# A change to a kernel

A Trainium2 kernel in Tile. Each change is traced through the code before it is run; then its result is given, and at the end why.

## The inputs

From the reference program:

~~~python
D_MODEL = 2048
BATCH = 1
SEQ = 256
DEPTH = 1
N_MEM = 256
EPS = 1e-5
D_MIX = D_MODEL
D_A = D_MIX // 2
D_B = D_MIX - D_A
CHUNK = 128
A_GROUPS = 8
A_GROUP_DIM = D_A // A_GROUPS
HEAD_DIM = 64
B_Q_HEADS = D_B // HEAD_DIM
B_KV_HEADS = 2
B_GROUP = B_Q_HEADS // B_KV_HEADS
WINDOW = 128
BLOCK = 128
X_HEADS = 4
X_HEAD_DIM = D_MODEL // X_HEADS
D_FF = 5632
IN_COLS = 2 * D_A + D_B + 2 * B_KV_HEADS * HEAD_DIM
NEG = -1e30
kernel_name = "hybrid_sgu_swa_sink_macaron_layer"
_drawn_inputs = setup_inputs
def setup_inputs(seed: int = 0) -> dict:
    key = jax.random.key(seed)
    ks = jax.random.split(key, 32)
    L, D, F = DEPTH, D_MODEL, D_FF
    def nrm(k, shape, scale):
        return jax.random.normal(k, shape, dtype=jnp.float32) * scale
    def gain(k, shape):
        return 1.0 + 0.05 * jax.random.normal(k, shape, dtype=jnp.float32)
    return {
        "x": nrm(ks[0], (BATCH, SEQ, D), 1.0),
        "mem": nrm(ks[1], (BATCH, N_MEM, D), 1.0),
        "g_ffn1": gain(ks[2], (L, D)),
        "w1_gate": nrm(ks[3], (L, D, F), D ** -0.5),
        "w1_up": nrm(ks[4], (L, D, F), D ** -0.5),
        "w1_down": nrm(ks[5], (L, F, D), F ** -0.5),
        "g_mix": gain(ks[6], (L, D)),
        "w_in": nrm(ks[7], (L, D, IN_COLS), D ** -0.5),
        "g_v": gain(ks[8], (L, D_A)),
        "w_s": nrm(ks[9], (L, A_GROUPS, CHUNK, CHUNK), 0.5 * CHUNK ** -0.5),
        "b_s": 1.0 + 0.1 * jax.random.normal(ks[10], (L, A_GROUPS, CHUNK), dtype=jnp.float32),
        "sinks": nrm(ks[11], (L, B_Q_HEADS), 0.5),
        "g_a_out": gain(ks[12], (L, D_A)),
        "g_b_out": gain(ks[13], (L, D_B)),
        "w_out": nrm(ks[14], (L, D_MIX, D), D_MIX ** -0.5),
        "g_x": gain(ks[15], (L, D)),
        "g_mem": gain(ks[16], (L, D)),
        "w_xq": nrm(ks[17], (L, D, D), D ** -0.5),
        "w_xkv": nrm(ks[18], (L, D, 2 * D), D ** -0.5),
        "w_xo": nrm(ks[19], (L, D, D), D ** -0.5),
        "g_ffn2": gain(ks[20], (L, D)),
        "w2_gate": nrm(ks[21], (L, D, F), D ** -0.5),
        "w2_up": nrm(ks[22], (L, D, F), D ** -0.5),
        "w2_down": nrm(ks[23], (L, F, D), F ** -0.5),
        "g_final": gain(ks[24], (D,)),
    }
def setup_inputs(seed=0):
    import zlib
    import numpy as np
    out = dict(_drawn_inputs(seed))
    spreads = {}
    factors = {'g_v': 7.448, 'sinks': 4.316, 'g_x': 8.0, 'g_mem': 8.0, 'g_ffn2': 3.952}
    for name, (base, spread) in spreads.items():
        noise = np.random.default_rng([zlib.crc32(name.encode()), seed]).standard_normal(out[name].shape)
        drawn = base * np.exp(spread * noise) if base else spread * noise
        out[name] = __import__('jax').numpy.asarray(drawn.astype(out[name].dtype))
    for name, factor in factors.items():
        out[name] = (out[name] * factor).astype(out[name].dtype)
    return out
~~~

## The kernel

This version passes the check below. Parts that the changes do not touch are left out, as marked.

~~~python
from contextlib import ExitStack
import concourse.bass as bass
import concourse.tile as tile
from concourse import mybir
from concourse.masks import make_identity
from concourse._compat import with_exitstack
F32 = mybir.dt.float32
F32R = mybir.dt.float32r
AF = mybir.ActivationFunctionType
ALU = mybir.AluOpType
AX = mybir.AxisListType
P = 128
T = 256
TB = 2
D = 2048
DA = 1024
EPS = 1e-5
WARM = 9
NEG = -1e30
NG = D // 512
G_FFN1, G_MIX, G_X, G_MEM, G_FFN2, G_Y, B_S = 0, 16, 32, 48, 64, 80, 96
N_SMALL = 104
@with_exitstack
def layer_kernel(
# ... lines 25 to 39 stand in the diff
    w_out: bass.AP,
# ... lines 41 to 55 stand in the diff
    acc = ctx.enter_context(tc.tile_pool(name="acc", bufs=4, space=bass.MemoryType.PSUM))
    trp = ctx.enter_context(tc.tile_pool(name="trp", bufs=4, space=bass.MemoryType.PSUM))
    uid = [0]
    def nm(s):
        uid[0] += 1
        return f"{s}_{uid[0]}"
    def m4(s):
        return mid.tile([P, 1024], F32, tag="m4", name=nm(s))
    def s2(s):
        return tmp.tile([P, 512], F32, tag="s2", name=nm(s))
    def bank(s):
        return trp.tile([P, 512], F32, tag="tr", name=nm(s))
    warm = const.tile([P, P], F32, name="warm")
    nc.vector.memset(warm, 0.0)
    nc.scalar.copy(tiny.tile([P, 1], F32, tag="warmed", name="warmed"), warm[:, :1])
    wps = bank("warm")
    for i in range(WARM):
        nc.tensor.matmul(wps[:, :P], warm, warm, start=True, stop=True)
    ident = const.tile([P, P], F32, name="ident")
    make_identity(nc, ident)
    sm = const.tile([P, N_SMALL], F32, name="sm")
# ... lines 77 to 79 left out
    mhalf = const.tile([P, 2], F32, name="mhalf")
# ... lines 81 to 83 left out
    nc.gpsimd.affine_select(
        out=band[:, :P], in_=band[:, :P], compare_op=ALU.is_gt, fill=NEG,
        base=0, pattern=[[1, P]], channel_multiplier=-1,
    )
    nc.gpsimd.affine_select(
        out=band[:, P:], in_=band[:, P:], compare_op=ALU.is_ge, fill=NEG,
        base=0, pattern=[[-1, P]], channel_multiplier=1,
    )
    h = const.tile([P, TB, D], F32, name="h")
    def rstd_of(parts, n, width, nt=TB):
        ss = tiny.tile([P, nt], F32, tag="ss", name=nm("ss"))
        if n > 1:
            nc.vector.tensor_reduce(out=ss, in_=parts, axis=AX.X, op=ALU.add)
        else:
            ss = parts.rearrange("p t n -> p (t n)")
        ms = tiny.tile([P, nt], F32, tag="ms", name=nm("ms"))
        nc.vector.tensor_scalar(ms, ss, 1.0 / width, EPS, op0=ALU.mult, op1=ALU.add)
        rs = tiny.tile([P, nt], F32, tag="rs", name=nm("rs"), bufs=8)
        nc.gpsimd.tensor_tensor(rs, ms, mhalf[:, :nt], ALU.pow)
        return rs
# ... lines 104 to 113 stand in the diff
            out=lo, in0=src, scalar=g, in1=hi.bitcast(F32), op0=ALU.mult, op1=ALU.subtract
        )
    def split(hi, lo, src):
        nc.scalar.copy(hi, src)
        nc.vector.tensor_tensor(lo, src, hi.bitcast(F32), ALU.subtract)
# ... lines 119 to 253 stand in the diff
        src = pkv[tb][:, :P].rearrange("p (g d) -> p g d", g=2)
        for dup in range(2):
            nc.vector.tensor_scalar_mul(k2[:, :, dup, :], src, rs2[:, tb:tb + 1])
        v2 = const.tile([P, P], F32, name=f"vv{tb}")
        nc.vector.tensor_scalar_mul(v2, pkv[tb][:, P:256], rs2[:, tb:tb + 1])
        kd.append(k2)
        vv.append(v2)
    kT = s2("kT").rearrange("p (g t) -> p g t", g=2)
    pk = bank("kTp")
    for g in range(2):
        for tb in range(TB):
            nc.tensor.transpose(
                pk[:, (g * TB + tb) * P:(g * TB + tb + 1) * P],
                kd[tb][:, g, :, :].rearrange("p a d -> p (a d)"), ident,
            )
# ... lines 269 to 280 stand in the diff
            for i in range(2):
                for tb in range(TB):
                    col = (j * 4 + c + i) * P
                    nc.tensor.transpose(
                        pt[:, (i * TB + tb) * P:(i * TB + tb + 1) * P],
                        qs[tb][:, col:col + P], ident,
# ... lines 287 to 293 stand in the diff
    nc.gpsimd.affine_select(
        out=wsv, in_=wsv, compare_op=ALU.is_ge, fill=0.0,
        base=0, pattern=[[0, 8], [1, P]], channel_multiplier=-1,
    )
    gv = m4("gv")
# ... lines 299 to 311 stand in the diff
            out=v[tb], in0=v[tb], scalar=rsv[:, tb:tb + 1], in1=gv, op0=ALU.mult, op1=ALU.mult
# ... lines 313 to 338 stand in the diff
        ns = n + 1
        per = 4 // ns
        span = P * ns
        for half in range(2):
            po = bank("wop")
            den = tiny.tile([P, 8], F32, tag="den", name=nm("den"))
            esk = tiny.tile([P, 8], F32, tag="esk", name=nm("esk"))
            for q0 in [b + par for par in range(2) for b in range(0, 8, 2 * per)]:
                hs = slice(q0, q0 + 2 * per - 1, 2)
                ps = bank("sc")
                pv = ps.rearrange("p (a s) -> p a s", a=per)
                for a in range(per):
                    hd = half * 8 + q0 + 2 * a
                    r = (hd % 2) * 64
                    nc.tensor.matmul(
                        pv[:, a, :],
                        qT[hd // 8][r:r + 64, (hd // 2) % 4, n * P:(n + 1) * P],
                        kT[r:r + 64, hd // 8, T - span if n else 0:T if n else P],
                        start=True, stop=True,
                    )
                sc = s2("scs")
                sv = sc.rearrange("p (a s) -> p a s", a=per)
# ... lines 361 to 377 left out
                for a in range(per):
                    for b in range(ns):
                        at = (a * ns + b) * P
                        nc.tensor.transpose(
                            pt[:, at:at + P], sv[:, a, b * P:(b + 1) * P], ident
                        )
                pts = s2("pTs")
                nc.vector.tensor_copy(pts, pt)
                for a in range(per):
                    for b in range(ns):
                        at = (a * ns + b) * P
                        nc.tensor.matmul(
                            po[:, (q0 + 2 * a) * 64:(q0 + 2 * a + 1) * 64],
                            pts[:, at:at + P],
                            vv[b][:, half * 64:(half + 1) * 64],
                            start=b == 0, stop=b == ns - 1,
                        )
            nc.scalar.activation(esk, esk, AF.Exp)
            nc.vector.tensor_tensor(den, den, esk, ALU.add)
            nc.vector.reciprocal(den, den)
            nc.vector.tensor_tensor(
                yb[n][:, half * 512:(half + 1) * 512].rearrange("p (a d) -> p a d", a=8),
                po.rearrange("p (a d) -> p a d", a=8),
# ... lines 401 to 437 stand in the diff
            ps = bank(s)
# ... lines 439 to 471 stand in the diff
        for tb in range(TB):
            passes = [(q[:, k, tb * P:(tb + 1) * P], m[:, k, :])
                      for k in range(4) for q, m in ((qh, kh), (qh, kl), (ql, kh))]
            products(pv[:, tb, :], passes)
        mx = tiny.tile([P, TB], F32, tag="xmx", name=nm("xmx"))
        nc.vector.tensor_reduce(out=mx, in_=pv, axis=AX.X, op=ALU.max)
        nc.vector.tensor_scalar_mul(mx, mx, -XS)
        pr = s2("pr").rearrange("p (b m) -> p b m", b=2)
        den = tiny.tile([P, TB], F32, tag="xden", name=nm("xden"))
        for tb in range(TB):
            nc.scalar.activation(
                pr[:, tb, :], pv[:, tb, :], AF.Exp, bias=mx[:, tb:tb + 1], scale=XS,
# ... lines 484 to 486 left out
        for tb in range(TB):
            nc.vector.tensor_scalar_mul(pr[:, tb, :], pr[:, tb, :], den[:, tb:tb + 1])
        pt = bank("xpT")
        ptv = pt.rearrange("p (b t) -> p b t", b=2)
        for b in range(2):
            for tb in range(TB):
                nc.tensor.transpose(
                    ptv[:, b, tb * P:(tb + 1) * P], pr[:, tb, b * P:(b + 1) * P], ident
                )
        ph, pl = [
            tmp.tile([P, 512], F32R, tag="s2", name=nm("xpTs")).rearrange("p (b t) -> p b t", b=2)
            for _ in range(2)
# ... lines 499 to 523 stand in the diff
        nc.gpsimd.dma_start(g, rows[1:2, j * 1024:(j + 1) * 1024].to_broadcast([P, 1024]))
        gf.append(g)
    partsf = [tiny.tile([P, NG], F32, tag="partsf", name=nm("partsf")) for _ in range(TB)]
    hg = [[None] * NG for _ in range(TB)]
    def on_final(j, tb):
        hb = h[:, tb, j * 512:(j + 1) * 512]
        square_into(partsf[tb][:, j:j + 1], hb, 512)
        hg[tb][j] = s2("hg")
# ... lines 532 to 538 stand in the diff
            o = hg[tb][i]
            if i == 1 or i > tb + 2:
                nc.scalar.activation(o, o, AF.Copy, scale=rsf)
            else:
                nc.vector.tensor_scalar_mul(o, o, rsf)
            nc.sync.dma_start(out[tb * P:(tb + 1) * P, i * 512:(i + 1) * 512], o)
def kernel(**inputs):
    import numpy as np
    import concourse.bacc as bacc
    from concourse.bass_utils import run_bass_kernel_spmd
    a = {k: np.asarray(v) for k, v in inputs.items()}
    def cols(g):
        return g.reshape(-1, P).T
    x = a["x"].reshape(T, D)
    mem = a["mem"].reshape(T, D)
    g_y = np.concatenate([a["g_a_out"][0], a["g_b_out"][0]])
    small = np.concatenate(
        [cols(a["g_ffn1"][0]), cols(a["g_mix"][0]), cols(a["g_x"][0]), cols(a["g_mem"][0]),
         cols(a["g_ffn2"][0]), cols(g_y), a["b_s"][0].T], axis=1,
    )
    rows = np.zeros((2, D), a["g_final"].dtype)
    rows[0, :DA] = a["g_v"][0]
# ... lines 561 to 567 stand in the diff
        "rows": rows,
# ... lines 569 to 587 stand in the diff
    ]
    args.append(nc.dram_tensor("out", (T, D), F32, kind="ExternalOutput").ap())
    with tile.TileContext(nc) as tc:
        layer_kernel(tc, *args)
    r = run_bass_kernel_spmd(nc, [arrays], core_ids=[0])
    return r.results[0]["out"].reshape(1, T, D)
~~~

## The check

Each version is built for the chip and then run in the instruction-level simulator with its race detector on. The run must end, and the outputs must be finite and agree with the reference within bounds. A version can fail by a data race, a semaphore race, a deadlock, NaN or inf, wrong values, a read of memory that it has not written, or a refusal by the build. The simulator fills memory that was never written with NaN and refuses most reads of bytes that still belong to an earlier tile. Tile gives a tile its slot at its first write; tiles of one tag take their slots in the order in which the code first writes them, while other ready work may be reordered; a deadlock over slots is found when the kernel is built.

## Change 1, to the kernel above

~~~diff
--- before.py
+++ after.py
@@ -25,15 +25,13 @@
     ctx: ExitStack,
     tc: tile.TileContext,
     x: bass.AP,
-    xT: bass.AP,
     mem: bass.AP,
     memT: bass.AP,
     small: bass.AP,
     rows: bass.AP,
     sinks: bass.AP,
     wsT: bass.AP,
-    w1_gate: bass.AP,
-    w1_up: bass.AP,
+    w1_gu: bass.AP,
     w1_down: bass.AP,
     w_in: bass.AP,
     w_in_kv: bass.AP,
@@ -41,15 +39,14 @@
     w_xq: bass.AP,
     w_xkv: bass.AP,
     w_xo: bass.AP,
-    w2_gate: bass.AP,
-    w2_up: bass.AP,
+    w2_gu: bass.AP,
     w2_down: bass.AP,
     out: bass.AP,
 ):
     nc = tc.nc
     const = ctx.enter_context(tc.tile_pool(name="const", bufs=1))
     stream = ctx.enter_context(tc.tile_pool(name="stream", bufs=2))
-    tp = ctx.enter_context(tc.tile_pool(name="tp", bufs=8))
+    fp = ctx.enter_context(tc.tile_pool(name="fp", bufs=5))
     mid = ctx.enter_context(tc.tile_pool(name="mid", bufs=12))
     tmp = ctx.enter_context(tc.tile_pool(name="tmp", bufs=8))
     tiny = ctx.enter_context(tc.tile_pool(name="tiny", bufs=4))
@@ -104,10 +101,6 @@
     def square_into(parts_ap, src, width):
         junk = s2("junk")
         nc.scalar.activation(junk[:, :width], src, AF.Square, accum_out=parts_ap)
-    def pair(s):
-        hi = tp.tile([P, 4, T], F32R, tag="hi", name=nm(s + "h"))
-        lo = tp.tile([P, 4, T], F32R, tag="lo", name=nm(s + "l"))
-        return hi, lo
     def split_scaled(hi, lo, src, g):
         nc.scalar.activation(hi, src, AF.Copy, scale=g)
         nc.vector.scalar_tensor_tensor(
@@ -119,135 +112,348 @@
     def products(o, passes):
         for i, (a, b) in enumerate(passes):
             nc.tensor.matmul(o, a, b, start=i == 0, stop=i == len(passes) - 1)
-    def group_from_rows(s, src, gcol=None, into=None):
-        if into is None:
-            hi, lo = pair(s)
+    NAMES = {
+        "N": ("A11", "A21", "A12", "A22"),
+        "C": ("A11", "A12", "A21", "A22", "S3", "S5"),
+        "S": ("A11", "A22", "A12", "S3", "S1", "S2", "S4"),
+    }
+    LAID = {
+        "N": ((0, 0), (0, 1), (1, 0), (1, 1)),
+        "C": ((0, 0), (1, 0), (0, 1), (1, 1)),
+        "S": ((0, 1), (0, 0), (1, 1), (1, 0)),
+    }
+    class Pair:
+        def __init__(self, s, kind, slot=None):
+            self.kind = kind
+            slot = slot or ("S" if kind == "S" else "C")
+            n, bufs = (7, 3) if slot == "S" else (6, 5)
+            hi = fp.tile([P, n, P], F32R, tag="h" + slot, name=nm(s + "h"), bufs=bufs)
+            lo = fp.tile([P, n, P], F32R, tag="l" + slot, name=nm(s + "l"), bufs=bufs)
+            k = len(NAMES[kind])
+            self.hi, self.lo = hi[:, :k, :], lo[:, :k, :]
+        def __getitem__(self, name):
+            i = NAMES[self.kind].index(name)
+            return self.hi[:, i, :], self.lo[:, i, :]
+    def fill_sums(s, p, raw):
+        f = s2(s + "f").rearrange("p (k t) -> p k t", k=4)
+        if p.kind == "C":
+            f = f[:, :2, :]
+            nc.vector.tensor_tensor(f, raw[:, 0:2, :], raw[:, 2:4, :], ALU.subtract)
+            split(p.hi[:, :4, :], p.lo[:, :4, :], raw)
+            split(p.hi[:, 4:, :], p.lo[:, 4:, :], f)
         else:
-            hi, lo = [into(s).rearrange("p (k t) -> p k t", k=4) for _ in range(2)]
-        for half in range(2):
-            ps = bank(s)
-            pv = ps.rearrange("p (k t) -> p k t", k=2)
-            for i in range(2):
+            nc.vector.tensor_tensor(
+                f[:, 0:2, :], raw[:, 0:1, :].to_broadcast([P, 2, P]), raw[:, 1:3, :], ALU.subtract
+            )
+            split(p.hi[:, :3, :], p.lo[:, :3, :], raw[:, 1:, :])
+            nc.vector.tensor_tensor(f[:, 2, :], raw[:, 1, :], f[:, 1, :], ALU.subtract)
+            nc.vector.tensor_tensor(f[:, 3, :], raw[:, 3, :], f[:, 2, :], ALU.subtract)
+            split(p.hi[:, 3:, :], p.lo[:, 3:, :], f)
+    def transposed(s, kind, src):
+        ps = bank(s).rearrange("p (k t) -> p k t", k=4)
+        for i, (k, tb) in enumerate(LAID[kind]):
+            nc.tensor.transpose(ps[:, i, :], src(tb, k), ident)
+        return ps
+    def row_tile(kind, v, k):
+        return v[:, k::2, :] if kind == "C" else v[:, 2 * k:2 * k + 2, :]
+    def pair_from_rows(s, kind, src, gcol, slot=None):
+        ps = transposed(s, kind, src)
+        p = Pair(s, kind, slot)
+        if kind == "N":
+            for k in range(2):
+                g = sm[:, gcol + k:gcol + k + 1]
+                split_scaled(row_tile("N", p.hi, k), row_tile("N", p.lo, k), row_tile("N", ps, k), g)
+            return p
+        raw = s2(s + "r").rearrange("p (k t) -> p k t", k=4)
+        for k in range(2):
+            g = sm[:, gcol + k:gcol + k + 1]
+            nc.scalar.activation(row_tile(kind, raw, k), row_tile(kind, ps, k), AF.Copy, scale=g)
+        fill_sums(s, p, raw)
+        return p
+    def pair_from_dram(s, srcT, i, gcol):
+        raw = s2(s + "r").rearrange("p (k t) -> p k t", k=2)
+        nc.sync.dma_start(raw, srcT[i * T:(i + 1) * T, :].rearrange("(k p) t -> p k t", p=P))
+        p = Pair(s, "N", KINDS[i])
+        for k in range(2):
+            c = gcol + 2 * i + k
+            v = raw[:, k, :].rearrange("p (b t) -> p b t", b=2)
+            split_scaled(row_tile("N", p.hi, k), row_tile("N", p.lo, k), v, sm[:, c:c + 1])
+        return p
+    SLOT = {"B12": 0, "B11": 1, "B22": 2, "B21": 3}
+    PLAIN = (
+        ("11", ("A11", "B11"), ("A12", "B21")),
+        ("22", ("A21", "B12"), ("A22", "B22")),
+        ("12", ("A11", "B12"), ("A12", "B22")),
+        ("21", ("A21", "B11"), ("A22", "B21")),
+    )
+    MIXED = (
+        ("P2", ("A11", "B11"), ("A12", "B21")),
+        ("Q5", ("A21", "B12"), ("A22", "B22")),
+        ("Q3", ("S3", "B12"), ("S5", "B22")),
+        ("Q4", ("A21", "B11"), ("A22", "B21")),
+    )
+    SEVEN = (
+        ("P1", ("A11", "B11")),
+        ("P2", ("A12", "B21")),
+        ("Q3", ("S4", "B22")),
+        ("Q5", ("S1", "T1")),
+        ("Q7", ("S3", "T3")),
+        ("Q6", ("S2", "T2")),
+        ("Q4", ("A22", "T4")),
+    )
+    PRODUCTS = {"N": PLAIN, "C": MIXED, "S": SEVEN}
+    class Unit:
+        def __init__(self, s, kinds):
+            self.s = s
+            self.kinds = kinds
+            self.left = {}
+            for kind in kinds:
+                for name, *terms in PRODUCTS[kind]:
+                    self.left[name] = self.left.get(name, 0) + 3 * len(terms)
+            self.begun = set()
+            self.banks = {}
+        def __getitem__(self, name):
+            return self.banks[name]
+        def mm(self, name, a, b):
+            if name not in self.banks:
+                pool, tag = (trp, "tr") if name in ("P1", "Q6", "Q7") else (acc, "acc")
+                self.banks[name] = pool.tile([P, 512], F32, tag=tag, name=nm(self.s + name))
+            (ah, al), (bh, bl) = a, b
+            for x, y in ((ah, bh), (al, bh), (ah, bl)):
+                self.left[name] -= 1
+                nc.tensor.matmul(
+                    self.banks[name], x, y, start=name not in self.begun, stop=self.left[name] == 0
+                )
+                self.begun.add(name)
+        def chunk(self, w, p, pieces=False):
+            s = self.s
+            raw = stream.tile([P, 4, 512], F32, tag="raw", name=nm(s + "w"), bufs=3)
+            wh = stream.tile([P, 4, 512], F32R, tag="wh", name=nm(s + "wh"))
+            wl = stream.tile([P, 4, 512], F32R, tag="wl", name=nm(s + "wl"))
+            b = {}
+            if p.kind == "S":
+                nc.sync.dma_start(raw, w)
+                t = stream.tile([P, 4, 512], F32, tag="t", name=nm(s + "t"), bufs=1)
+                th = stream.tile([P, 4, 512], F32R, tag="th", name=nm(s + "th"), bufs=1)
+                tl = stream.tile([P, 4, 512], F32R, tag="tl", name=nm(s + "tl"), bufs=1)
+                split(wh[:, 1:, :], wl[:, 1:, :], raw[:, 1:, :])
+                nc.vector.tensor_tensor(
+                    t[:, 0:2, :], raw[:, 1:3, :], raw[:, 0:1, :].to_broadcast([P, 2, 512]), ALU.add
+                )
+                nc.vector.tensor_tensor(t[:, 2, :], t[:, 0, :], raw[:, 2, :], ALU.add)
+                nc.vector.tensor_tensor(t[:, 3, :], t[:, 2, :], raw[:, 3, :], ALU.add)
+                split(th, tl, t)
+                for i, name in enumerate(("T1", "T3", "T2", "T4")):
+                    b[name] = th[:, i, :], tl[:, i, :]
+            elif pieces:
+                for i in (1, 3, 0, 2):
+                    nc.sync.dma_start(raw[:, i, :], w[:, i, :])
+                    split(wh[:, i, :], wl[:, i, :], raw[:, i, :])
+            else:
+                nc.sync.dma_start(raw, w)
+                split(wh, wl, raw)
+            for name, i in SLOT.items():
+                b[name] = wh[:, i, :], wl[:, i, :]
+            for name, *terms in PRODUCTS[p.kind]:
+                for an, bn in terms:
+                    self.mm(name, p[an], b[bn])
+    BLOCKS = (("11", 0, 0), ("22", 1, 1), ("12", 0, 1), ("21", 1, 0))
+    def unit(s, w, cb, pairs):
+        u = Unit(s, [p.kind for p in pairs])
+        for i, p in enumerate(pairs):
+            u.chunk(w[i, cb], p)
+        return {(tb, j): u[name] for name, tb, j in BLOCKS}
+    def narrow_unit(s, w, pairs):
+        ps = [acc.tile([P, 512], F32, tag="acc", name=nm(s)) for _ in range(TB)]
+        for c in range(2):
+            raw = stream.tile([P, 8, 256], F32, tag="raw", name=nm(s + "w"), bufs=3)
+            wh = stream.tile([P, 8, 256], F32R, tag="wh", name=nm(s + "wh"))
+            wl = stream.tile([P, 8, 256], F32R, tag="wl", name=nm(s + "wl"))
+            nc.sync.dma_start(raw, w[c, 0])
+            split(wh, wl, raw)
+            for k in range(8):
+                p = pairs[(c * 8 + k) // 2]
                 for tb in range(TB):
-                    nc.tensor.transpose(
-                        pv[:, i, tb * P:(tb + 1) * P], src(tb, 2 * half + i), ident
-                    )
-            k0 = 2 * half
-            if gcol is None:
-                split(hi[:, k0:k0 + 2, :], lo[:, k0:k0 + 2, :], pv)
-            else:
-                for i in range(2):
-                    g = sm[:, gcol + k0 + i:gcol + k0 + i + 1]
-                    split_scaled(hi[:, k0 + i, :], lo[:, k0 + i, :], pv[:, i, :], g)
-        return hi, lo
-    def group_from_dram(s, srcT, gi, gcol):
-        raw = m4(s + "r").rearrange("p (k t) -> p k t", k=4)
-        hi, lo = pair(s)
-        def fill(k0, n):
-            r = gi * 512 + k0 * P
-            nc.sync.dma_start(
-                raw[:, k0:k0 + n, :],
-                srcT[r:r + n * P, :].rearrange("(k p) t -> p k t", p=P),
-            )
-            for k in range(k0, k0 + n):
-                c = gcol + gi * 4 + k
-                split_scaled(hi[:, k, :], lo[:, k, :], raw[:, k, :], sm[:, c:c + 1])
-        return (hi, lo), fill
-    def unit(s, w, cb, groups, order=None, r0=0, fills=None, apart=False):
-        kt = w.shape[3]
-        ncol = w.shape[4]
-        n = len(groups) * 4 // kt
-        ps = [acc.tile([P, 512], F32, tag="acc", name=nm(s)) for _ in range(TB)]
-        for at, ci in enumerate(range(n) if order is None else order):
-            raw = stream.tile([P, kt, ncol], F32, tag="raw", name=nm(s + "w"), bufs=3)
-            wh = stream.tile([P, kt, ncol], F32R, tag="wh", name=nm(s + "wh"))
-            wl = stream.tile([P, kt, ncol], F32R, tag="wl", name=nm(s + "wl"))
-            step = kt if fills is None else 1 if at == 0 else 2
-            for k in range(0, kt, step):
-                ks = slice(k, k + step)
-                if fills is not None:
-                    fills[ci](k, step)
-                nc.sync.dma_start(raw[:, ks, :], w[r0 + ci, cb, :, ks, :])
-                split(wh[:, ks, :], wl[:, ks, :], raw[:, ks, :])
-            steps = [(k, tb) for k in range(kt) for tb in range(TB)]
-            if apart and at == n - 1:
-                steps.sort(key=lambda step: step[1])
-            for k, tb in steps:
-                hi, lo = groups[(ci * kt + k) // 4]
-                kg = k % 4
-                sl = slice(tb * P, (tb + 1) * P)
-                o = ps[tb][:, :ncol]
-                first = at == 0 and k == 0
-                last = at == n - 1 and k == kt - 1
-                nc.tensor.matmul(o, hi[:, kg, sl], wh[:, k, :], start=first, stop=False)
-                nc.tensor.matmul(o, hi[:, kg, sl], wl[:, k, :], start=False, stop=False)
-                nc.tensor.matmul(o, lo[:, kg, sl], wh[:, k, :], start=False, stop=last)
+                    hi, lo = p[f"A{tb + 1}{k % 2 + 1}"]
+                    for i, (x, y) in enumerate(((hi, wh), (lo, wh), (hi, wl))):
+                        nc.tensor.matmul(
+                            ps[tb][:, :256], x, y[:, k, :],
+                            start=c + k + i == 0, stop=c == 1 and k == 7 and i == 2,
+                        )
         return ps
-    def ffn(s, groups, rs, wg, wu, wd, on_block, fills=None, apart=False):
-        for p0, p1 in ((0, 4), (4, 8), (8, 11)):
-            acts = []
-            for c in range(p0, p1):
-                pg = unit(s + "g", wg, c, groups, fills=None if c else fills)
-                pu = unit(s + "u", wu, c, groups)
-                if callable(rs):
-                    rs = rs()
-                sg = [s2("sg") for _ in range(TB)]
-                for tb in range(TB):
-                    nc.scalar.activation(sg[tb], pg[tb], AF.Silu, scale=rs[:, tb:tb + 1])
-                for tb in range(TB):
-                    nc.vector.scalar_tensor_tensor(
-                        out=sg[tb], in0=pu[tb], scalar=rs[:, tb:tb + 1], in1=sg[tb],
-                        op0=ALU.mult, op1=ALU.mult,
-                    )
-                acts.append(
-                    group_from_rows(s + "a", lambda tb, i: sg[tb][:, i * P:(i + 1) * P])
+    def mixed_unit(s, w, cb, pairs, early, pre=None, first=False):
+        u = Unit(s, [p.kind for p in pairs] if pre is None else KINDS)
+        last = max(i for i, k in enumerate(u.kinds) if k == "S")
+        for i in range(len(u.kinds)):
+            if pre is not None:
+                pre(i)
+            u.chunk(w[i, cb], pairs[i], pieces=first and i < 2)
+            if i == last:
+                early(u)
+        return u
+    KINDS = "CCSCSCSC"
+    KINDS_D = "CCSCSCSC" + "CCSCCSC" + "CCSCCSC"
+    def early_of(s):
+        got = {}
+        def early(u):
+            p1, v, z = s2(s + "p1"), s2(s + "v"), s2(s + "z")
+            nc.scalar.copy(p1, u["P1"])
+            nc.vector.tensor_tensor(v, u["Q6"], p1, ALU.subtract)
+            nc.vector.tensor_tensor(z, u["Q7"], v, ALU.add)
+            got.update(p1=p1, v=v, z=z)
+        return got, early
+    def add_early(s, c, j0):
+        def early(u):
+            p1, v, z = s2(s + "p1"), s2(s + "v"), s2(s + "z")
+            hb = [[h[:, tb, (j0 + j) * 512:(j0 + j + 1) * 512] for j in range(2)] for tb in range(TB)]
+            nc.scalar.activation(p1, u["P1"], AF.Copy, scale=c)
+            nc.vector.scalar_tensor_tensor(
+                out=v, in0=u["Q6"], scalar=c, in1=p1, op0=ALU.mult, op1=ALU.subtract
+            )
+            nc.vector.scalar_tensor_tensor(
+                out=z, in0=u["Q7"], scalar=c, in1=v, op0=ALU.mult, op1=ALU.add
+            )
+            nc.vector.tensor_tensor(hb[0][0], hb[0][0], p1, ALU.add)
+            nc.vector.tensor_tensor(hb[0][1], hb[0][1], v, ALU.add)
+            nc.vector.tensor_tensor(hb[1][1], hb[1][1], z, ALU.add)
+            nc.vector.tensor_tensor(hb[1][0], hb[1][0], z, ALU.subtract)
+        return early
+    def add_late(u, c, j0, on_block=None):
+        for name, tb, j in (("P2", 0, 0), ("Q5", 1, 1), ("Q5", 0, 1), ("Q3", 0, 1), ("Q4", 1, 0)):
+            hb = h[:, tb, (j0 + j) * 512:(j0 + j + 1) * 512]
+            nc.vector.scalar_tensor_tensor(
+                out=hb, in0=u[name], scalar=c, in1=hb, op0=ALU.mult, op1=ALU.add
+            )
+            if on_block is not None and (name, tb) != ("Q5", 0):
+                on_block(j0 + j, tb)
+    def ffn(s, n1, rs, wgu, wd, on_block, pre=None):
+        acts = []
+        for c in range(11):
+            got, early = early_of(s + "g")
+            u = mixed_unit(s + "g", wgu, c, n1, early, pre=None if c else pre, first=pre is not None and c == 0)
+            if callable(rs):
+                rs = rs()
+            c12, c22 = s2(s + "u"), s2(s + "u")
+            p1, v, z = got["p1"], got["v"], got["z"]
+            nc.vector.tensor_tensor(p1, u["P2"], p1, ALU.add)
+            nc.scalar.activation(p1, p1, AF.Silu, scale=rs[:, 0:1])
+            nc.vector.tensor_tensor(c22, u["Q5"], z, ALU.add)
+            nc.vector.tensor_tensor(v, u["Q5"], v, ALU.add)
+            nc.vector.tensor_tensor(c12, u["Q3"], v, ALU.add)
+            nc.vector.tensor_tensor(z, u["Q4"], z, ALU.subtract)
+            nc.scalar.activation(z, z, AF.Silu, scale=rs[:, 1:2])
+            for tb, (up, sg) in enumerate(((c12, p1), (c22, z))):
+                nc.vector.scalar_tensor_tensor(
+                    out=up, in0=up, scalar=rs[:, tb:tb + 1], in1=sg, op0=ALU.mult, op1=ALU.mult
                 )
-            for j in range(NG):
-                pd = unit(s + "d", wd, j, acts, r0=p0, apart=apart and j == NG - 1)
-                for tb in range(TB):
-                    hb = h[:, tb, j * 512:(j + 1) * 512]
-                    nc.vector.scalar_tensor_tensor(
-                        out=hb, in0=pd[tb], scalar=0.5, in1=hb, op0=ALU.mult, op1=ALU.add
-                    )
-                    if p1 == 11:
-                        on_block(j, tb)
-    def next_norm(s, gcol):
+            rows_ = (c12, c22)
+            a = m4(s + "a").rearrange("p (q k t) -> p q k t", q=2, k=4)
+            for q in range(2):
+                ps = transposed(
+                    s + "a", KINDS_D[2 * c + q],
+                    lambda tb, k: rows_[tb][:, (2 * q + k) * P:(2 * q + k + 1) * P],
+                )
+                nc.scalar.copy(a[:, q], ps)
+                acts.append(a[:, q])
+        spans = ((0, 8), (8, 15), (15, 22))
+        pairs = [None] * 22
+        for half, parts in ((0, (0,)), (1, (0, 1)), (0, (1, 2)), (1, (2,))):
+            idx = [i for q in parts for i in range(*spans[q])]
+            u = Unit(s + "d", [KINDS_D[i] for i in idx])
+            last = max(i for i in idx if KINDS_D[i] == "S")
+            for i in idx:
+                if pairs[i] is None:
+                    pairs[i] = Pair(s + "a", KINDS_D[i])
+                    fill_sums(s + "a", pairs[i], acts[i])
+                u.chunk(wd[i, half], pairs[i])
+                if i == last:
+                    add_early(s + "d", 0.5, 2 * half)(u)
+            add_late(u, 0.5, 2 * half, on_block if 2 in parts else None)
+    def next_norm(s, gcol, kinds=None):
         parts = tiny.tile([P, TB, NG], F32, tag="parts", name=nm("parts"))
-        groups = [None] * NG
+        pairs = [None] * 8
+        done = [0] * NG
+        st = {}
         def on_block(j, tb):
             square_into(parts[:, tb, j:j + 1], h[:, tb, j * 512:(j + 1) * 512], 512)
-            if tb < TB - 1:
+            done[j] += 1
+            if kinds is None:
+                if done[j] == TB:
+                    make(j, lambda tb, c: h[:, tb, c:c + P])
                 return
-            groups[j] = group_from_rows(
-                s,
-                lambda tb, i: h[:, tb, j * 512 + i * P:j * 512 + (i + 1) * P],
-                gcol + 4 * j,
-            )
-        return parts, groups, on_block
-    made = [group_from_dram("n1", xT, gi, G_FFN1) for gi in range(NG)]
-    n1 = [m[0] for m in made]
-    def rs1():
-        parts1 = tiny.tile([P, TB, NG], F32, tag="parts", name=nm("parts"))
+            if j < 2:
+                if done[0] + done[1] < 2 * TB:
+                    return
+                st["est"] = rstd_of(parts[:, :, :2], 2, 1024)
+                for i in range(2):
+                    scaled(i)
+            elif done[j] == TB:
+                scaled(j)
+        def scaled(j):
+            r = [s2(s + "s") for _ in range(TB)]
+            for tb in range(TB):
+                nc.scalar.activation(
+                    r[tb], h[:, tb, j * 512:(j + 1) * 512], AF.Copy, scale=st["est"][:, tb:tb + 1]
+                )
+            make(j, lambda tb, c: r[tb][:, c - j * 512:c - j * 512 + P])
+        def make(j, src):
+            for i in (2 * j, 2 * j + 1):
+                pairs[i] = pair_from_rows(
+                    s, "N" if kinds is None else kinds[i],
+                    lambda tb, k: src(tb, (2 * i + k) * P), gcol + 2 * i, KINDS[i],
+                )
+        def rs():
+            if kinds is None:
+                return rstd_of(parts, NG, D)
+            return rstd_left(parts, st["est"])
+        return pairs, on_block, rs
+    def rstd_left(parts, est):
+        ss = tiny.tile([P, TB], F32, tag="ss", name=nm("ss"))
+        nc.vector.tensor_reduce(out=ss, in_=parts, axis=AX.X, op=ALU.add)
+        ms = tiny.tile([P, TB], F32, tag="ms", name=nm("ms"))
+        nc.vector.tensor_scalar(ms, ss, 1.0 / D, EPS, op0=ALU.mult, op1=ALU.add)
+        nc.vector.tensor_tensor(ms, ms, est, ALU.mult)
+        nc.vector.tensor_tensor(ms, ms, est, ALU.mult)
+        rs = tiny.tile([P, TB], F32, tag="rs", name=nm("rs"), bufs=8)
+        nc.gpsimd.tensor_tensor(rs, ms, mhalf, ALU.pow)
+        return rs
+    n1 = [None] * 8
+    parts1 = tiny.tile([P, TB, NG], F32, tag="parts", name=nm("parts"))
+    est1 = []
+    def pre1(i):
+        if i % 2:
+            return
+        j = i // 2
+        nc.sync.dma_start(
+            h[:, :, j * 512:(j + 1) * 512],
+            x[:, j * 512:(j + 1) * 512].rearrange("(b p) d -> p b d", p=P),
+        )
         for tb in range(TB):
-            nc.sync.dma_start(h[:, tb, :], x[tb * P:(tb + 1) * P, :])
-            for j in range(NG):
-                square_into(parts1[:, tb, j:j + 1], h[:, tb, j * 512:(j + 1) * 512], 512)
-        return rstd_of(parts1, NG, D)
-    parts2, n2, on2 = next_norm("n2", G_MIX)
-    ffn("f1", n1, rs1, w1_gate, w1_up, w1_down, on2, fills=[m[1] for m in made])
-    rs2 = rstd_of(parts2, NG, D)
+            square_into(parts1[:, tb, j:j + 1], h[:, tb, j * 512:(j + 1) * 512], 512)
+        if j == 0:
+            est1.append(rstd_of(parts1[:, :, :1], 1, 512))
+        r = [s2("n1s") for _ in range(TB)]
+        for tb in range(TB):
+            nc.scalar.activation(
+                r[tb], h[:, tb, j * 512:(j + 1) * 512], AF.Copy, scale=est1[0][:, tb:tb + 1]
+            )
+        for q in (i, i + 1):
+            n1[q] = pair_from_rows(
+                "n1", KINDS[q],
+                lambda tb, k: r[tb][:, (2 * (q - i) + k) * P:(2 * (q - i) + k + 1) * P],
+                G_FFN1 + 2 * q,
+            )
+    n2, on2, rs2_ = next_norm("n2", G_MIX)
+    ffn("f1", n1, lambda: rstd_left(parts1, est1[0]), w1_gu, w1_down, on2, pre=pre1)
+    rs2 = rs2_()
     mT = []
     partsm = tiny.tile([P, TB, NG], F32, tag="parts", name=nm("parts"))
-    def mem_group():
-        j = len(mT)
-        group, fill = group_from_dram("mT", memT, j, G_MEM)
-        fill(0, 4)
-        mT.append(group)
+    def mem_squares(j):
         for tb in range(TB):
             mr = s2("mr")
             nc.gpsimd.dma_start(mr, mem[tb * P:(tb + 1) * P, j * 512:(j + 1) * 512])
             square_into(partsm[:, tb, j:j + 1], mr, 512)
-    pkv = unit("kv", w_in_kv, 0, n2)
+    pkv = narrow_unit("kv", w_in_kv, n2)
     kd, vv = [], []
     for tb in range(TB):
         k2 = s2("kd")[:, :256].rearrange("p (g a d) -> p g a d", g=2, a=2)
@@ -269,12 +475,12 @@
     nc.vector.tensor_copy(kT.rearrange("p g t -> p (g t)"), pk)
     qs = [m4("qs") for _ in range(TB)]
     qT = []
+    pq = unit("q", w_in, 2, n2)
+    for name, tb, j in BLOCKS:
+        nc.scalar.activation(
+            qs[tb][:, j * 512:(j + 1) * 512], pq[tb, j], AF.Copy, scale=rs2[:, tb:tb + 1]
+        )
     for j in range(2):
-        pq = unit("q", w_in, 4 + j, n2)
-        for tb in range(TB):
-            nc.scalar.activation(
-                qs[tb][:, j * 512:(j + 1) * 512], pq[tb], AF.Copy, scale=rs2[:, tb:tb + 1]
-            )
         qt = m4("qT").rearrange("p (c t) -> p c t", c=4)
         for c in range(0, 4, 2):
             pt = bank("qTp")
@@ -287,7 +493,7 @@
                     )
             nc.scalar.copy(qt[:, c:c + 2, :], pt.rearrange("p (c t) -> p c t", c=2))
         qT.append(qt)
-        mem_group()
+        mem_squares(j)
     wst = m4("wst")
     nc.gpsimd.dma_start(wst, wsT)
     wsv = wst.rearrange("p (g t) -> p g t", g=8)
@@ -299,13 +505,13 @@
     nc.gpsimd.dma_start(gv, rows[0:1, :DA].to_broadcast([P, DA]))
     v = [m4("v") for _ in range(TB)]
     partsv = tiny.tile([P, TB, 2], F32, tag="partsv", name="partsv")
+    pv_ = unit("v", w_in, 1, n2)
     for j in range(2):
-        pv_ = unit("v", w_in, 2 + j, n2)
-        mem_group()
-        for tb in range(TB):
-            vb = v[tb][:, j * 512:(j + 1) * 512]
-            nc.scalar.activation(vb, pv_[tb], AF.Gelu, scale=rs2[:, tb:tb + 1])
-            square_into(partsv[:, tb, j:j + 1], vb, 512)
+        mem_squares(2 + j)
+    for name, tb, j in BLOCKS:
+        vb = v[tb][:, j * 512:(j + 1) * 512]
+        nc.scalar.activation(vb, pv_[tb, j], AF.Gelu, scale=rs2[:, tb:tb + 1])
+        square_into(partsv[:, tb, j:j + 1], vb, 512)
     rsv = rstd_of(partsv, 2, DA)
     for tb in range(TB):
         nc.vector.scalar_tensor_tensor(
@@ -313,26 +519,26 @@
         )
     ya = [m4("u") for _ in range(TB)]
     partsa = tiny.tile([P, TB, 2], F32, tag="partsa", name="partsa")
-    for j in range(2):
-        pu = unit("u", w_in, j, n2)
-        for tb in range(TB):
-            ub = ya[tb][:, j * 512:(j + 1) * 512]
-            nc.scalar.activation(ub, pu[tb], AF.Gelu, scale=rs2[:, tb:tb + 1])
-            psv = bank("sv")
-            for i in range(4):
-                g = j * 4 + i
-                nc.tensor.matmul(
-                    psv[:, i * P:(i + 1) * P], wsv[:, g, :], v[tb][:, g * P:(g + 1) * P],
-                    start=True, stop=True,
-                )
-            for i in range(4):
-                g = j * 4 + i
-                blk = ub[:, i * P:(i + 1) * P]
-                nc.vector.scalar_tensor_tensor(
-                    out=blk, in0=psv[:, i * P:(i + 1) * P], scalar=sm[:, B_S + g:B_S + g + 1],
-                    in1=blk, op0=ALU.add, op1=ALU.mult,
-                )
-            square_into(partsa[:, tb, j:j + 1], ub, 512)
+    pu = unit("u", w_in, 0, n2)
+    mT += [pair_from_dram("mT", memT, i, G_MEM) for i in range(8)]
+    for name, tb, j in BLOCKS:
+        ub = ya[tb][:, j * 512:(j + 1) * 512]
+        nc.scalar.activation(ub, pu[tb, j], AF.Gelu, scale=rs2[:, tb:tb + 1])
+        psv = bank("sv")
+        for i in range(4):
+            g = j * 4 + i
+            nc.tensor.matmul(
+                psv[:, i * P:(i + 1) * P], wsv[:, g, :], v[tb][:, g * P:(g + 1) * P],
+                start=True, stop=True,
+            )
+        for i in range(4):
+            g = j * 4 + i
+            blk = ub[:, i * P:(i + 1) * P]
+            nc.vector.scalar_tensor_tensor(
+                out=blk, in0=psv[:, i * P:(i + 1) * P], scalar=sm[:, B_S + g:B_S + g + 1],
+                in1=blk, op0=ALU.add, op1=ALU.mult,
+            )
+        square_into(partsa[:, tb, j:j + 1], ub, 512)
     rsm = rstd_of(partsm, NG, D)
     yb = [m4("yb") for _ in range(TB)]
     for n in range(TB):
@@ -401,37 +607,25 @@
                 den.unsqueeze(2).to_broadcast([P, 8, 64]),
                 ALU.mult,
             )
-    mv = []
-    for hd in range(4):
-        pv_ = unit("mv", w_xkv, 4 + hd, mT)
-        vt = m4("mv")
-        for tb in range(TB):
-            nc.scalar.activation(vt[:, tb * 512:(tb + 1) * 512], pv_[tb], AF.Copy, scale=rsm[:, tb:tb + 1])
-        mv.append(vt)
-    def scaled_groups(s, rows_, parts, gcol):
-        rs = rstd_of(parts, 2, DA)
-        for tb in range(TB):
-            nc.vector.tensor_scalar_mul(rows_[tb], rows_[tb], rs[:, tb:tb + 1])
-        return [
-            group_from_rows(
-                s, lambda tb, i: rows_[tb][:, gi * 512 + i * P:gi * 512 + (i + 1) * P],
-                gcol + 4 * gi,
-            )
-            for gi in range(2)
-        ]
-    partsb = tiny.tile([P, TB, 2], F32, tag="partsb", name="partsb")
-    for tb in range(TB):
-        for j in range(2):
-            square_into(partsb[:, tb, j:j + 1], yb[tb][:, j * 512:(j + 1) * 512], 512)
-    gb = scaled_groups("yb", yb, partsb, G_Y + 8)
-    ga = scaled_groups("ya", ya, partsa, G_Y)
+    mv = [m4("mv") for _ in range(4)]
+    for cb in range(2):
+        pv_ = unit("mv", w_xkv, 2 + cb, mT)
+        for name, tb, j in BLOCKS:
+            nc.scalar.activation(
+                mv[2 * cb + j][:, tb * 512:(tb + 1) * 512], pv_[tb, j], AF.Copy, scale=rsm[:, tb:tb + 1]
+            )
     def m4r(s):
         return mid.tile([P, 1024], F32R, tag="m4", name=nm(s))
     def split4(s, src):
         hi, lo = m4r(s), m4r(s)
         split(hi, lo, src)
         return hi, lo
-    def transposed4(s, src):
+    def rows_scaled(s, ps, rs):
+        out_ = [[s2(s) for _ in range(TB)] for _ in range(2)]
+        for name, tb, j in BLOCKS:
+            nc.scalar.activation(out_[j][tb], ps[tb, j], AF.Copy, scale=rs[:, tb:tb + 1])
+        return out_
+    def transposed4(s, rows_):
         flat = m4(s)
         dst = flat.rearrange("p (k t) -> p k t", k=4)
         for half in range(2):
@@ -439,33 +633,53 @@
             pv = ps.rearrange("p (k t) -> p k t", k=2)
             for i in range(2):
                 for tb in range(TB):
-                    nc.tensor.transpose(
-                        pv[:, i, tb * P:(tb + 1) * P], src(tb, 2 * half + i), ident
-                    )
+                    c = (2 * half + i) * P
+                    nc.tensor.transpose(pv[:, i, tb * P:(tb + 1) * P], rows_[tb][:, c:c + P], ident)
             nc.vector.tensor_copy(dst[:, 2 * half:2 * half + 2, :], pv)
         return flat
-    def rows_scaled(s, ps, rs):
-        out_ = [s2(s) for _ in range(TB)]
+    mk = []
+    for cb in range(2):
+        kr = rows_scaled("mk", unit("mk", w_xkv, cb, mT), rsm)
+        for j in range(2):
+            mk.append(transposed4("mkT", kr[j]))
+    def scaled_pairs(s, rows_, parts, gcol, k0):
+        rs = rstd_of(parts, 2, DA)
         for tb in range(TB):
-            nc.scalar.activation(out_[tb], ps[tb], AF.Copy, scale=rs[:, tb:tb + 1])
-        return out_
-    mk = []
-    for hd in range(4):
-        kr = rows_scaled("mk", unit("mk", w_xkv, hd, mT), rsm)
-        mk.append(transposed4("mkT", lambda tb, i: kr[tb][:, i * P:(i + 1) * P]))
-    parts3, n3, on3 = next_norm("n3", G_X)
-    for j in range(NG):
-        po = unit("wo", w_out, j, ga + gb, order=[2, 3, 0, 1])
-        for tb in range(TB):
-            hb = h[:, tb, j * 512:(j + 1) * 512]
-            nc.vector.tensor_tensor(hb, po[tb], hb, ALU.add)
-            on3(j, tb)
-    rs3 = rstd_of(parts3, NG, D)
+            nc.vector.tensor_scalar_mul(rows_[tb], rows_[tb], rs[:, tb:tb + 1])
+        return [
+            pair_from_rows(
+                s, KINDS[k0 + i],
+                lambda tb, k: rows_[tb][:, (2 * i + k) * P:(2 * i + k + 1) * P],
+                gcol + 2 * i,
+            )
+            for i in range(4)
+        ]
+    partsb = tiny.tile([P, TB, 2], F32, tag="partsb", name="partsb")
+    for tb in range(TB):
+        for j in range(2):
+            square_into(partsb[:, tb, j:j + 1], yb[tb][:, j * 512:(j + 1) * 512], 512)
+    ny = scaled_pairs("ya", ya, partsa, G_Y, 0) + scaled_pairs("yb", yb, partsb, G_Y + 8, 4)
+    n3, on3, rs3_ = next_norm("n3", G_X)
+    for cb in range(2):
+        u = mixed_unit("wo", w_out, cb, ny, add_early("wo", 1.0, 2 * cb))
+        add_late(u, 1.0, 2 * cb, on3)
+    rs3 = rs3_()
     XS = float(512 ** -0.5)
     xo = []
+    qr = {}
     for hd in range(4):
-        qr = rows_scaled("xq", unit("xq", w_xq, hd, n3), rs3)
-        qh, ql = group_from_rows("xqT", lambda tb, i: qr[tb][:, i * P:(i + 1) * P], into=m4r)
+        if hd % 2 == 0:
+            both = rows_scaled("xq", unit("xq", w_xq, hd // 2, n3), rs3)
+            qr[hd], qr[hd + 1] = both
+        qh, ql = [m4r("xqT") for _ in range(2)]
+        qh, ql = [t.rearrange("p (k t) -> p k t", k=4) for t in (qh, ql)]
+        for half in range(2):
+            pv = bank("xqTp").rearrange("p (k t) -> p k t", k=2)
+            for i in range(2):
+                for tb in range(TB):
+                    c = (2 * half + i) * P
+                    nc.tensor.transpose(pv[:, i, tb * P:(tb + 1) * P], qr[hd][tb][:, c:c + P], ident)
+            split(qh[:, 2 * half:2 * half + 2, :], ql[:, 2 * half:2 * half + 2, :], pv)
         kh, kl = [t.rearrange("p (k m) -> p k m", k=4) for t in split4("mkh", mk[hd])]
         ps = bank("xs")
         pv = ps.rearrange("p (b m) -> p b m", b=2)
@@ -499,25 +713,29 @@
         ]
         split(ph, pl, ptv)
         vh, vl = [t.rearrange("p (b c) -> p b c", b=2) for t in split4("mvh", mv[hd])]
-        hi, lo = pair("xo")
         for half in range(2):
-            ps = bank("xo")
-            pv = ps.rearrange("p (k t) -> p k t", k=2)
+            pv = bank("xo").rearrange("p (k t) -> p k t", k=2)
             for i in range(2):
                 dt_ = 2 * half + i
                 passes = [(m[:, b, dt_ * P:(dt_ + 1) * P], p[:, b, :])
                           for b in range(2) for m, p in ((vh, ph), (vh, pl), (vl, ph))]
                 products(pv[:, i, :], passes)
-            split(hi[:, 2 * half:2 * half + 2, :], lo[:, 2 * half:2 * half + 2, :], pv)
-        xo.append((hi, lo))
-    parts4, n4, on4 = next_norm("n4", G_FFN2)
-    for j in range(NG):
-        po = unit("xo", w_xo, j, xo)
-        for tb in range(TB):
-            hb = h[:, tb, j * 512:(j + 1) * 512]
-            nc.vector.tensor_tensor(hb, po[tb], hb, ALU.add)
-            on4(j, tb)
-    rs4 = rstd_of(parts4, NG, D)
+            i = 2 * hd + half
+            raw = s2("xor").rearrange("p (k t) -> p k t", k=4)
+            for k in range(2):
+                v_ = pv[:, k, :].rearrange("p (b t) -> p b t", b=2)
+                if KINDS[i] == "C":
+                    nc.scalar.copy(row_tile("C", raw, k), v_)
+                else:
+                    for tb in range(TB):
+                        nc.scalar.copy(raw[:, LAID["S"].index((k, tb)), :], v_[:, tb, :])
+            xo.append(Pair("xo", KINDS[i]))
+            fill_sums("xo", xo[-1], raw)
+    n4, on4, rs4_ = next_norm("n4", G_FFN2, KINDS)
+    for cb in range(2):
+        u = mixed_unit("xo", w_xo, cb, xo, add_early("xo", 1.0, 2 * cb))
+        add_late(u, 1.0, 2 * cb, on4)
+    rs4 = rs4_()
     gf = []
     for j in range(2):
         g = m4("gf")
@@ -532,7 +750,7 @@
         nc.vector.tensor_tensor(
             hg[tb][j], hb, gf[j // 2][:, (j % 2) * 512:(j % 2 + 1) * 512], ALU.mult
         )
-    ffn("f2", n4, rs4, w2_gate, w2_up, w2_down, on_final, apart=True)
+    ffn("f2", n4, rs4, w2_gu, w2_down, on_final)
     for tb in range(TB):
         rsf = rstd_of(partsf[tb].rearrange("p (t n) -> p t n", t=1), NG, D, 1)
         for i in range(NG):
@@ -561,7 +779,6 @@
     rows[1] = a["g_final"]
     arrays = {
         "x": x,
-        "xT": x.T,
         "mem": mem,
         "memT": mem.T,
         "small": small,
@@ -569,19 +786,31 @@
         "sinks": a["sinks"].reshape(1, 16),
         "wsT": a["w_s"][0].transpose(2, 0, 1).reshape(P, 8 * P),
     }
-    def chunks(w, ncol=512):
+    def chunks(w, ncol):
         kt = 2048 // ncol
         r, c = w.shape
         return w.reshape(r // (kt * P), kt, P, c // ncol, ncol).transpose(0, 3, 2, 1, 4)
-    for w in ("w1_gate", "w1_up", "w1_down", "w_in", "w_out", "w_xq", "w_xkv", "w_xo",
-              "w2_gate", "w2_up", "w2_down"):
-        if w == "w_in":
-            arrays["w_in"] = chunks(a[w][0][:, :3 * DA])
-            arrays["w_in_kv"] = chunks(a[w][0][:, 3 * DA:], 256)
-        else:
-            arrays[w] = chunks(a[w][0])
+    def quads(w1, w2):
+        r, c = w1.shape
+        v = np.stack([w1, w2]).reshape(2, r // T, 2, P, c // 512, 512)
+        v = v.transpose(1, 4, 3, 2, 0, 5)[:, :, :, :, ::-1]
+        return v.reshape(r // T, c // 512, P, 4, 512)
+    def halves(w):
+        r, c = w.shape
+        v = w.reshape(r, c // 1024, 2, 512)
+        return quads(v[:, :, 0].reshape(r, c // 2), v[:, :, 1].reshape(r, c // 2))
+    for f in ("w1", "w2"):
+        arrays[f + "_gu"] = quads(a[f + "_gate"][0], a[f + "_up"][0])
+        arrays[f + "_down"] = halves(a[f + "_down"][0])
+        if f == "w1":
+            arrays["w_in"] = halves(a["w_in"][0][:, :3 * DA])
+            arrays["w_in_kv"] = chunks(a["w_in"][0][:, 3 * DA:], 256)
+            for w in ("w_out", "w_xq", "w_xkv", "w_xo"):
+                arrays[w] = halves(a[w][0])
     arrays = {f"in_{k}": np.ascontiguousarray(v) for k, v in arrays.items()}
-    nc = bacc.Bacc("TRN2", target_bir_lowering=False, num_devices=1)
+    nc = bacc.Bacc(
+        "TRN2", target_bir_lowering=False, num_devices=1, dynamic_dma_scratch_size=4096
+    )
     args = [
         nc.dram_tensor(k, v.shape, mybir.dt.from_np(v.dtype), kind="ExternalInput").ap()
         for k, v in arrays.items()
~~~

### Trace

1. Hunks in order.
- Signature: `xT` is dropped, and gate and up are merged into `w1_gu` and `w2_gu`.
- Pools: `tp` is replaced by `fp`, with tags hC/lC (5 slots, [P,6,P]) and hS/lS (3 slots, [P,7,P]).
- `pair` is removed.
- Large hunk: `Pair`, `fill_sums`, `Unit` (PSUM tags acc and tr), stream tags raw, wh, wl, t, th, tl, then `ffn`, `next_norm`, `rstd_left` and `pre1`.
- q, v, u: one `unit` with four acc banks. `mT` is built after the u unit.
- mv, mk, `ny`, wo, xq, xo and n4 move to pairs.
- Host: `quads`, `halves`, DMA scratch of 4096.

2. SBUF, in KiB per partition.
- `h` 16, `mid` 48, `tmp` 16.
- stream: raw 24, wh 16, wl 16, t/th/tl 24, total 80.
- fp: 2×5×3 + 2×3×3.5 = 51.
- Sum 211 KiB = 216064 B.
- The Trainium skill, "SBUF — State Buffer", gives 224 KiB active per partition. Less 4096 B of scratch, that leaves 225280 B.
- Constants: warm 512, ident 512, sm 416, vv 1024, band about 1024, total about 3.5 KB.
- tiny: about 18 tags × 4 slots × 32 B, about 2.5 KB.
- The total is near 222100 B, about 3 KB under the limit. Lines 77 to 83 are left out, so the margin is approximate.

3. Layout. `quads` yields (i, cb, p, k, s reversed): slot 0 = (k0,w2) = B12, slot 1 = B11, slot 2 = B22, slot 3 = B21. This matches `SLOT`. `halves` makes cb a 1024-column block, so q = 2, v = 1, u = 0, mk = 0,1 and mv = 2,3 agree with their uses.

4. Left operands.
- C raw = A11, A12, A21, A22. Then f = A11−A21 (S3) and A12−A22 (S5).
- S raw = A21, A11, A22, A12, and `raw[:, 1:]` = A11, A22, A12 as in `NAMES`.
- f0 = A21−A11 (S3), f1 = A21−A22 (S1), f2 = 2A11-free: A11−A21+A22 (S2), f3 = A12−S2 (S4).
- `row_tile` S with k=0 takes slots 0,1, both k=0. For C, `k::2` takes slots 0,2. The gains land on the right feature tile.

5. Right operands. Write a..d = A11, A12, A21, A22 and e, f, g, h = B11, B12, B21, B22. Then T1 = e+f, T3 = h+f, T2 = e+f+h, T4 = e+f+g+h.

6. S algebra, with P1 = ae, P2 = bg, Q3 = (b−a+c−d)h, Q5 = (c−d)(e+f), Q7 = (c−a)(f+h), Q6 = (a−c+d)(e+f+h), Q4 = d(e+f+g+h).
- v = Q6−P1. Then z = Q7+v = (a−c)e + d(e+f+h) − ae = −ce+de+df+dh.
- C22 = Q5+z = ce+cf−de−df −ce+de+df+dh = cf+dh. Right.
- C21 = Q4−z = dg+ce. Right.
- C12 = Q3+Q5+v. v = af+ah−ce−cf−ch+de+df+dh. Adding Q5 gives af+ah−ch+dh. Adding Q3 gives af+bh. Right.
- C11 = P1+P2. Right.

7. C chunks. P2 = C11, Q5 = cf+dh, Q4 = C21, Q3 = (a−c)f+(b−d)h, so Q3+Q5 = C12. `add_early` and `add_late` apply these sums to `h` with factor c. `on_block` skips only ("Q5",0), so block (0,1) fires after Q3.

8. Norm scale. Pairs carry `est`, and `rstd_left` gives (ms·est²)^−½ = rstd/est, so the product is rstd. Both token blocks are scaled before the S sums mix them. In `next_norm` with KINDS, `est` forms at the fourth block of cb 0, when `done[0]+done[1]` = 4. All four `parts[:, :, :2]` entries are written by then. `est1` lives in tag rs (8 slots) until `rstd_left`.

9. PSUM flags. `start=name not in self.begun` gives each bank one group. P1, Q6 and Q7 end at the last S chunk, where `early` reads them. `products` into `pv[:, i, :]` runs groups one after another, and finished data survives the later start.

10. PSUM slots in f1, c=0. tr holds P1, Q7, Q6 from chunk 2 to chunk 6, which leaves one slot for the transposes of `pre1(4)` and `pre1(6)`. Each is freed by `nc.scalar.activation(row_tile(kind, raw, k), ...)`, which needs only an s2 slot. acc holds P2, Q5, Q3, Q4. No cycle arises here.

11. s2 slots (8).
- `pre1`: r×2, raw and f make 4, with short junk tiles. p1, v, z come after `pre1(6)`.
- Steady state: p1, v, z, c12, c22 make 5. All are released by their own unit's epilogue.
- Final FFN down, group (1,(2,)): four `hg` tiles from half 0 stay live, plus p1, v, z make 7. The `fill_sums` tiles all belong to the previous group. In `add_late`, p1/v/z are gone, and junk8 is taken and freed before the eighth hg.
- xq: four qr + pr + ph + pl = 7. Then pr frees, and xor and f reach 8 at most with qr[hd] released. This fits.

12. fp slots in the down projection.
- Span 0 is CCSCSCSC: 5 C and 3 S, which is all slots. n1 is released by unit c=10.
- Group (1,(0,1)) rereads pairs 0 to 7 first, then builds 8 to 14 (5 C, 2 S) in freed slots.
- Group (0,(1,2)) rereads 8 to 14, but group (1,(0,1)) already read them for half 1, so they free. Then 15 to 21 fit.
- `on2` in that group builds n2[0..3] = C, C, S, C slots while 15 to 21 hold 5 C. n2[0] waits for group (1,(2,)) to read pair 15.
- Does that group depend on the waiting write? Its matmuls need acc freed by `add_late` (VectorE, no fp slot) and weight splits. The waiting transposes hold at most 4 tr banks, and the group needs P1, Q7, Q6 in tr at chunk 17. Same-tag order places the four n2 transposes first.
- Chunks 15 and 16 are C and use acc only. They release pairs 15 and 16, so n2[0] and n2[1] complete and free two banks. n2[2] takes the third S slot and frees a third bank. n2[3] waits for pair 18, after chunk 17, which has exactly three banks. The cycle is open, provided other ready work is reordered.

13. The same pattern in wo and xo.
- cb 0 builds n3[0..3] while `ny` holds all 8 slots. n3[0,1] free after chunks 0 and 1 of cb 1.
- n3[2] needs ny[2] released by chunk 2, which needs three tr banks (P1, Q7, Q6).
- For n3 (kind N), `ps` is read directly by `split_scaled` into the pair. So the banks of n3[2] and n3[3] stay held until their fp slots free, and both precede P1 in tag tr.
- Order of `make`: `add_late` blocks are (0,0), (1,1), (0,1), (1,0). j=1 completes first, so n3[2] (S), n3[3] (C), n3[0] and n3[1] are built in that order.
- Chunks 0 and 1 free two C slots, for n3[3] and n3[0]. n3[1] waits for ny[3], and n3[2] waits for an S slot, ny[2].
- Two banks stay held and two are free. P1 and Q7 take them, and Q6 has none.
- ny[2] is released only after its Q6 and Q4 matmuls. ny[3] needs chunk 3, whose matmuls follow into P2 without Q6. P2, Q5, Q3 are reachable, but Q4 of chunk 3 accumulates after Q4 of chunk 2 (A22×T4), which needs no tr bank either.
- So chunk 3 can complete with Q6 pending. wh has 2 slots (chunks 2 and 3), and Q6 reads only th/tl. ny[3] releases, n3[1] frees a bank, and Q6 runs. The cycle is open.

14. Step 12 under the corrected order: n2[2] gets the free S slot, and n2[3] and n2[0] take the slots of 15 and 16. That leaves three banks.

15. m4 slots (12).
- FFN: 11 `a` tiles, plus two `gf` in f2, make 13.
- `gf` is written first by DMA and read only in `on_final`. All 11 `a` tiles must exist before... a10 needs a slot: gf×2 + a0..a9 = 12.
- a0 frees when pairs 0 and 1 are filled, which needs C slots held by n4. Unit c=10's matmuls release n4, and they do not need a10. So a0 frees, and a10 follows.

16. `mT` takes slots as the u unit releases n2. mv, mk, ya and yb total 12 m4 at the mk stage, with v, qT and wst released by then. In xattn, mk and mv hold 8, and qh, ql, kh, kl make 12. vh and vl follow once the scores release.

17. Weighing. The algebra closes and no slot cycle was shown. The riskiest place is Q6 in wo cb 1, which is closed by `trp` for only three names and by chunk 3 being kind C. That relies on reordering, so a build-time deadlock is the main risk, ahead of space. The forecast is a pass.

Verdict before the run: it passes the check (chance of passing: 60 in 100).

### Result

The version passed the check. It also gave the right result on a Trainium2 chip.

## Why change 1 passed

A near version deadlocked:

~~~text
DeadlockException: Deadlock detected!
Tile n2h_897_5269 (needed by I-5271, InstActivation from kernel.py::105) is waiting for a slot of tag 'hC' of pool 'fp' (bufs=5); all of that tag's slots are held by n2h_841_4964, n2h_844_4975, n2h_848_4989, n2h_851_5000, n2h_894_5258.
Tile qwh_932_5471 (needed by I-5474, InstTensorCopy from kernel.py::110) is waiting for a slot of tag 'wh' of pool 'stream' (bufs=2); all of that tag's slots are held by kvwh_916_5364, qwh_925_5437.
Tile q12_929_5456 (needed by I-5457, InstMatmult from kernel.py::224) is waiting for a slot of tag 'acc' of pool 'acc' (bufs=4); all of that tag's slots are held by kv_910_5307, kv_911_5308, q11_927_5442, q22_928_5449.
[cut]
~~~

From that version to this one:

~~~diff
--- before.py
+++ after.py
@@ -157,7 +157,7 @@
     def row_tile(kind, v, k):
         return v[:, k::2, :] if kind == "C" else v[:, 2 * k:2 * k + 2, :]
-    def pair_from_rows(s, kind, src, gcol=None):
+    def pair_from_rows(s, kind, src, gcol, slot=None):
         ps = transposed(s, kind, src)
-        p = Pair(s, kind)
+        p = Pair(s, kind, slot)
         if kind == "N":
             for k in range(2):
@@ -174,5 +174,5 @@
         raw = s2(s + "r").rearrange("p (k t) -> p k t", k=2)
         nc.sync.dma_start(raw, srcT[i * T:(i + 1) * T, :].rearrange("(k p) t -> p k t", p=P))
-        p = Pair(s, "N")
+        p = Pair(s, "N", KINDS[i])
         for k in range(2):
             c = gcol + 2 * i + k
@@ -401,5 +401,5 @@
                 pairs[i] = pair_from_rows(
                     s, "N" if kinds is None else kinds[i],
-                    lambda tb, k: src(tb, (2 * i + k) * P), gcol + 2 * i,
+                    lambda tb, k: src(tb, (2 * i + k) * P), gcol + 2 * i, KINDS[i],
                 )
         def rs():
~~~

The tightest place is pool `fp`. The sets n2, `mT` and n3 each hold eight pairs that several units reread. `narrow_unit("kv", ...)` and the q, v and u units all run over the whole of n2, so all eight must be live together. `Pair` gives tag hC 5 slots and hS 3.

In the near version an "N" pair took no slot argument, so `slot or ("S" if kind == "S" else "C")` sent all eight to hC. The message shows this: n2h_897_5269 waits for 'hC' (bufs=5), held by five n2h tiles. Those five free only after the u unit. The u unit takes its 'acc' and 'wh' slots after the q and v units. In the message q already waits for both, held by kv tiles and earlier q tiles, and kv cannot finish without the missing pairs.

The rule comes from the code and the message: tiles of one tag that must be live together cannot outnumber its bufs. Passing `KINDS[i]` as the slot spreads the eight over "CCSCSCSC", 5 C and 3 S, which is exactly the slots that exist. `pair_from_dram` gets the same argument for `mT`; a deadlock there is likely but not run. The near version's deadlock was found at build, so it gave no program.

The trace in hindsight. Steps 12 to 14 decided it. They placed n2 by `KINDS[i]`, but never counted eight live N pairs against 5+3 slots.
- Step 12: "Group (0,(1,2)) rereads 8 to 14 ... already read them for half 1, so they free". This is loosely worded rather than false: they free after this group's half-0 read, which is their last.
- Step 12: "n2[0..3] = C, C, S, C" as build order. The order is 2, 3, 0, 1, corrected in 14.
- Step 13: "n3[0,1] free after chunks 0 and 1 of cb 1". Those two C slots go to n3[3] and n3[0], as the same step says further down.
- Step 11: "four qr + pr + ph + pl = 7". qr[hd] is already released, so at most 5.
- Step 4: "2A11-free" is meaningless; S2 = A11−A21+A22 is right.

Step 2's margin rested on left-out lines. The build settles space and step 13's reordering doubt.

To carry over. When a set of operand tiles is reread by several later units, count the whole set per pool tag, following any default that picks the tag, and compare each count with that tag's bufs.
